# A change to a kernel

A Trainium2 kernel in Tile. Each change is traced through the code before it is run; then its result is given, and at the end why.

## The inputs

From the reference program:

~~~python
D_MODEL = 1024
BATCH = 1
SEQ = 256
DEPTH = 1
HEAD_DIM = 64
N_HEADS_DSA = (D_MODEL // 2) // HEAD_DIM
N_HEADS_MOBA = (D_MODEL // 2) // HEAD_DIM
W_DSA = N_HEADS_DSA * HEAD_DIM
W_MOBA = N_HEADS_MOBA * HEAD_DIM
N_IDX_HEADS = 4
IDX_DIM = 64
DSA_TOPK = 256
MOBA_BLOCK = 256
MOBA_TOPK = 3
D_FF = ((8 * D_MODEL // 3 + 255) // 256) * 256
D_PLE = 256
ROPE_THETA = 10000.0
EPS = 1e-6
DSA_Q_BLOCK = 128
MOBA_Q_BLOCK = 16
IN_SPLITS = (W_DSA, HEAD_DIM, HEAD_DIM, N_IDX_HEADS * IDX_DIM, IDX_DIM, N_IDX_HEADS,
             W_MOBA, W_MOBA, W_MOBA)
N_IN = sum(IN_SPLITS)
kernel_name = "hymba_dsa_moba_hybrid_layer"
_drawn_inputs = setup_inputs
def setup_inputs(seed: int = 0) -> dict:
    key = jax.random.key(seed)
    ks = jax.random.split(key, 16)
    f32 = jnp.float32
    nrm = lambda k, shape, fan_in: jax.random.normal(k, shape, f32) * (fan_in ** -0.5)
    gain = lambda k, n: 1.0 + 0.02 * jax.random.normal(k, (DEPTH, n), f32)
    return {
        "x": jax.random.normal(ks[0], (BATCH, SEQ, D_MODEL), f32),
        "p": jax.random.normal(ks[1], (DEPTH, BATCH, SEQ, D_PLE), f32),
        "g_attn": gain(ks[2], D_MODEL),
        "w_in": nrm(ks[3], (DEPTH, D_MODEL, N_IN), D_MODEL),
        "g_idx_k": gain(ks[4], IDX_DIM),
        "w_out": nrm(ks[5], (DEPTH, W_DSA + W_MOBA, D_MODEL), W_DSA + W_MOBA),
        "g_ffn": gain(ks[6], D_MODEL),
        "w_gate": nrm(ks[7], (DEPTH, D_MODEL, D_FF), D_MODEL),
        "w_up": nrm(ks[8], (DEPTH, D_MODEL, D_FF), D_MODEL),
        "w_down": nrm(ks[9], (DEPTH, D_FF, D_MODEL), D_FF),
        "g_ple": gain(ks[10], D_MODEL),
        "w_ple_gate": nrm(ks[11], (DEPTH, D_MODEL, D_MODEL), D_MODEL),
        "w_ple_proj": nrm(ks[12], (DEPTH, D_PLE, D_MODEL), D_PLE),
        "g_final": 1.0 + 0.02 * jax.random.normal(ks[13], (D_MODEL,), f32),
    }
def setup_inputs(seed=0):
    import zlib
    import numpy as np
    out = dict(_drawn_inputs(seed))
    spreads = {}
    factors = {'g_attn': 2.886, 'g_idx_k': 4.099, 'g_ffn': 4.084, 'g_ple': 8.0, 'g_final': 2.734}
    for name, (base, spread) in spreads.items():
        noise = np.random.default_rng([zlib.crc32(name.encode()), seed]).standard_normal(out[name].shape)
        drawn = base * np.exp(spread * noise) if base else spread * noise
        out[name] = __import__('jax').numpy.asarray(drawn.astype(out[name].dtype))
    for name, factor in factors.items():
        out[name] = (out[name] * factor).astype(out[name].dtype)
    return out
~~~

## The kernel

This version passes the check below.

~~~python
from contextlib import ExitStack
import concourse.bass as bass
import concourse.tile as tile
from concourse import mybir
from concourse.masks import make_identity
from concourse._compat import with_exitstack
F32 = mybir.dt.float32
F32R = mybir.dt.float32r
BF16 = mybir.dt.bfloat16
I32 = mybir.dt.int32
AF = mybir.ActivationFunctionType
ALU = mybir.AluOpType
AX = mybir.AxisListType
P = 128
D = 1024
KD = D // P
NT = 2
DFF = 2816
KF = DFF // P
NQ = 512
EPS = 1e-6
BIG = 1e30
NEG = -3.0e38
SENT = -3.3e38
TOPK = 64
LOOK = 3
WARM = 36
PF = {"g2": 0.375, "g3": 0.375, "g4": 0.25}
NS = 2
W0 = 452
AW = 1 + 256 + W0
URG = 100
IN_GROUPS = [(512, 964), (964, 1476), (1476, 1988), (1988, 2500), (0, 512)]
FF_BLOCKS = [(b * NQ, min(NQ, DFF - b * NQ)) for b in range((DFF + NQ - 1) // NQ)]
def _chunks():
    out = []
    order = [(1, k, 1) for k in range(NS)] + [(1, k, 2) for k in range(NS, KD, 2)]
    order += [(g, k, 4) for g in range(2, 5) for k in (0, 4)]
    out += [(f"g{g}", k, nk, IN_GROUPS[g][1] - IN_GROUPS[g][0], "w_in", IN_GROUPS[g][0]) for g, k, nk in order]
    out.append(("pp", 0, 2, D, "w_ple_proj", 0))
    out += [("wo", k0, 2, D, "w_out", 0) for k0 in (4, 6, 0, 2)]
    for b, (f0, fw) in enumerate(FF_BLOCKS):
        out += [(f"f{b}_{j}", k0, 4, fw, w, f0) for j, w in enumerate(("w_gate", "w_up")) for k0 in (0, 4)]
    out += [("wd", k0, 2, D, "w_down", 0) for k0 in range(0, KF, 2)]
    out += [(f"pg{c}", k0, 4, NQ, "w_ple_gate", c * NQ) for c in range(2) for k0 in (0, 4)]
    return out
CHUNKS = _chunks()
@with_exitstack
def layer_kernel(
    ctx: ExitStack,
    tc: tile.TileContext,
    xa: bass.AP,
    x: bass.AP,
    pT: bass.AP,
    w: bass.AP,
    g_k: bass.AP,
    g_ffn: bass.AP,
    g_ple: bass.AP,
    g_fin: bass.AP,
    cs: bass.AP,
    out: bass.AP,
):
    nc = tc.nc
    ctx.enter_context(tc.manual_schedule(engines={mybir.EngineType.PE}))
    cst = ctx.enter_context(tc.tile_pool(name="cst", bufs=1))
    wp = ctx.enter_context(tc.tile_pool(name="wp", bufs=3))
    act = ctx.enter_context(tc.tile_pool(name="act", bufs=1))
    sm = ctx.enter_context(tc.tile_pool(name="sm", bufs=2))
    ps_acc = ctx.enter_context(tc.tile_pool(name="ps_acc", bufs=4, space=bass.MemoryType.PSUM))
    ps_aux = ctx.enter_context(tc.tile_pool(name="ps_aux", bufs=4, space=bass.MemoryType.PSUM))
    def acc(name):
        return ps_acc.tile([P, NQ], F32, tag="acc", name=name)
    def aux(name):
        return ps_aux.tile([P, NQ], F32, tag="aux", name=name)
    chunks, off = [], 0
    for kind, k0, nk, width, _, _ in CHUNKS:
        n = P * nk * width
        chunks.append((kind, k0, w[off : off + n].rearrange("(p n) -> p n", p=P), nk, width))
        off += n
    index = {(c[0], c[1]): i for i, c in enumerate(chunks)}
    ready = {}
    state = {"hi": 0, "lo": 0}
    tiles = {}
    def load(upto):
        while state["hi"] <= min(upto, len(chunks) - 1):
            i = state["hi"]
            kind, k0, src, nk, cw = chunks[i]
            n = nk * cw
            if nk == 1:
                raw = a2.tile([P, n], F32, tag="pr", name=f"raw{i}", bufs=4)
            else:
                raw = wp.tile([P, 2048], F32, tag="raw", name=f"raw{i}")
            nc.sync.dma_start(raw[:, :n], src)
            if i == len(chunks) - 1:
                hi = state["ff"].tile([P, 2048], F32R, tag="hidH", name=f"hi{i}", bufs=1)
            elif nk == 1:
                hi = a2.tile([P, n], F32R, tag="rt2", name=f"hi{i}")
            else:
                hi = wp.tile([P, 2048], F32R, tag="hi", name=f"hi{i}")
            step = cw * max(1, min(nk, 1024 // cw))
            for o in range(0, n, step):
                nc.scalar.copy(hi[:, o : o + step], raw[:, o : o + step])
            tiles[i] = (raw, hi)
            state["hi"] += 1
    def split(upto):
        load(upto)
        while state["lo"] <= min(upto, len(chunks) - 1):
            i = state["lo"]
            kind, k0, src, nk, cw = chunks[i]
            n = nk * cw
            raw, hi = tiles.pop(i)
            if i == len(chunks) - 1:
                lo = state["ff"].tile([P, 2048], F32R, tag="hidL", name=f"lo{i}", bufs=1)
            elif nk == 1:
                lo = a2.tile([P, n], F32R, tag="r0", name=f"lo{i}")
            else:
                lo = wp.tile([P, 2048], F32R, tag="lo", name=f"lo{i}")
            step = cw * max(1, min(nk, 1024 // cw))
            np_ = int(PF.get(kind, 0) * n) // P * P
            if np_:
                nc.gpsimd.tensor_tensor(
                    lo[:, n - np_ : n], raw[:, n - np_ : n], hi[:, n - np_ : n].bitcast(F32), op=ALU.subtract
                )
            cuts = list(range(0, n - np_, step)) + [n - np_]
            for o, e in zip(cuts, cuts[1:]):
                nc.vector.tensor_tensor(
                    lo[:, o:e], raw[:, o:e], hi[:, o:e].bitcast(F32), op=ALU.subtract
                )
            ready[i] = (
                hi[:, :n].rearrange("p (k w) -> p k w", k=nk),
                lo[:, :n].rearrange("p (k w) -> p k w", k=nk),
            )
            state["lo"] += 1
    def need(kind, k0):
        i = index[(kind, k0)]
        load(i + LOOK)
        split(i)
        return ready[i]
    def mm3(ps, aH, aL, wH, wL, start, stop):
        nc.tensor.matmul(ps, aH, wH, start=start, stop=False)
        nc.tensor.matmul(ps, aH, wL, start=False, stop=False)
        nc.tensor.matmul(ps, aL, wH, start=False, stop=stop)
    def urgent():
        return tc.high_priority(offset=URG)
    def tsl(t):
        return slice(t * P, (t + 1) * P)
    def rsqrt(m, n, name):
        y = sm.tile([P, n], F32, tag=f"rs_y{n}", name=f"{name}_y", bufs=6)
        i = sm.tile([P, n], I32, tag=f"rs_i{n}", name=f"{name}_i")
        a = sm.tile([P, n], F32, tag=f"rs_a{n}", name=f"{name}_a")
        h = sm.tile([P, n], F32, tag=f"rs_h{n}", name=f"{name}_h")
        nc.vector.tensor_scalar(i, m.bitcast(I32), 1, None, op0=ALU.arith_shift_right)
        nc.vector.tensor_scalar(y.bitcast(I32), i, -1.0, float(0x5F3759DF), op0=ALU.mult, op1=ALU.add)
        nc.vector.tensor_scalar(h, m, -0.5, None, op0=ALU.mult)
        for _ in range(3):
            if n == 1:
                nc.vector.scalar_tensor_tensor(a, y, h, y, op0=ALU.mult, op1=ALU.mult)
            else:
                nc.vector.tensor_tensor(a, y, y, op=ALU.mult)
                nc.vector.tensor_tensor(a, a, h, op=ALU.mult)
            nc.vector.scalar_tensor_tensor(y, a, 1.5, y, op0=ALU.add, op1=ALU.mult)
        return y
    actx = ExitStack()
    at = actx.enter_context(tc.tile_pool(name="at", bufs=1))
    a2 = actx.enter_context(tc.tile_pool(name="a2", bufs=2))
    wz = wp.tile([P, P], BF16, tag="pTr", name="wz", bufs=1)
    nc.vector.memset(wz, 0.0)
    wps = aux("warm")
    for i in range(WARM):
        nc.tensor.matmul(wps[:, :P], wz, wz, start=i == 0, stop=i == WARM - 1)
    XH = act.tile([P, KD, 256], F32R, tag="XH", name="XH")
    XL = act.tile([P, KD, 256], F32R, tag="XL", name="XL")
    g0 = {}
    pair = {}
    def load_a(k):
        if k < NS:
            raw = a2.tile([P, AW], F32, tag="pT", name=f"a{k}", bufs=2)
            hi = a2.tile([P, W0], F32R, tag="lg", name=f"ahi{k}")
            lo = a2.tile([P, W0], F32R, tag="rel", name=f"alo{k}")
        else:
            if k % 2 == 0:
                pair["raw"] = wp.tile([P, 2048], F32, tag="raw", name=f"a{k}")
                pair["hi"] = wp.tile([P, 2048], F32R, tag="hi", name=f"ahi{k}")
                pair["lo"] = wp.tile([P, 2048], F32R, tag="lo", name=f"alo{k}")
            j = k % 2
            raw = pair["raw"][:, j * AW : (j + 1) * AW]
            hi = pair["hi"][:, j * W0 : (j + 1) * W0]
            lo = pair["lo"][:, j * W0 : (j + 1) * W0]
        nc.sync.dma_start(raw, xa[k * P * AW : (k + 1) * P * AW].rearrange("(p n) -> p n", p=P))
        gain, xk, wk = raw[:, 0:1], raw[:, 1:257], raw[:, 257:AW]
        nc.scalar.activation(XH[:, k, :], xk, AF.Copy, scale=gain)
        if k == 0:
            nc.vector.tensor_copy(hi, wk)
        else:
            nc.scalar.copy(hi, wk)
        nc.vector.scalar_tensor_tensor(
            XL[:, k, :], xk, gain, XH[:, k, :].bitcast(F32), op0=ALU.mult, op1=ALU.subtract
        )
        nc.vector.tensor_tensor(lo, wk, hi.bitcast(F32), op=ALU.subtract)
        g0[k] = (hi, lo)
    for k in range(KD):
        load_a(k)
        if k < NS:
            split(k)
    split(NS)
    h = act.tile([P, NT, D], F32, tag="h", name="h")
    nc.sync.dma_start(h, x)
    split(NS + 1)
    mm = sm.tile([P, 2 * NT], F32, tag="mm", name="mm")
    m_x = mm[:, 0:NT]
    ssx = sm.tile([P, NT], F32, tag="ssx", name="ssx")
    for t in range(NT):
        junk = wp.tile([P, D], BF16, tag="pTr", name=f"junk{t}", bufs=1)
        nc.scalar.activation(junk, h[:, t, :], AF.Square, accum_out=ssx[:, t : t + 1])
    split(NS + 2)
    load(NS + 3)
    cst_cs = cst.tile([P, NT, P], F32, tag="cs", name="cst_cs")
    nc.sync.dma_start(cst_cs, cs)
    gk = cst.tile([P, 64], F32, tag="gk", name="gk")
    nc.sync.dma_start(gk, g_k.partition_broadcast(P))
    ident = cst.tile([P, P], F32, tag="ident", name="ident")
    make_identity(nc, ident)
    ones = cst.tile([P, 1], F32, tag="ones", name="ones")
    nc.gpsimd.memset(ones, 1.0)
    with actx:
        cadd = at.tile([P, 256], F32, tag="cadd", name="cadd")
        init = at.tile([P, 256], F32, tag="init", name="init")
        for tl, fill in ((cadd, BIG), (init, NEG)):
            nc.gpsimd.memset(tl, 0.0)
            nc.gpsimd.affine_select(
                out=tl[:, P:256], in_=tl[:, P:256], pattern=[[-1, P]], compare_op=ALU.is_ge,
                fill=fill, base=0, channel_multiplier=1,
            )
        kcs = at.tile([P, NT, P], F32, tag="kcs", name="kcs")
        qcs = at.tile([P, NT, P], F32, tag="qcs", name="qcs")
        yH = act.tile([P, KD, 256], F32R, tag="yH", name="yH")
        yL = act.tile([P, KD, 256], F32R, tag="yL", name="yL")
        idxT = at.tile([P, 4, 256], F32, tag="idxT", name="idxT")
        qbT = at.tile([P, 4, 256], F32, tag="qbT", name="qbT")
        kbT = at.tile([P, 4, 256], F32, tag="kbT", name="kbT")
        qaT = at.tile([P, 4, 256], F32, tag="qaT", name="qaT")
        va = at.tile([P, NT, 64], F32, tag="va", name="va")
        vb = at.tile([P, NT, NQ], F32, tag="vb", name="vb")
        w4 = at.tile([P, NT, 4], F32, tag="w4", name="w4")
        dmask = at.tile([P, NT, 256], F32, tag="dmask", name="dmask")
        plan = {}
        def tick(*key):
            for f in plan.pop(key, ()):
                f()
        def piece(g, pss, k, ts):
            if g == 0:
                (wH, wL), r = g0[k], slice(None)
            else:
                c0 = max(c[1] for c in chunks if c[0] == f"g{g}" and c[1] <= k)
                wH, wL = need(f"g{g}", c0)
                wH, wL = wH[:, k - c0, :], wL[:, k - c0, :]
            width = wH.shape[1]
            for n, (aT, wT) in enumerate(((XH, wH), (XL, wH), (XH, wL)) if len(ts) > 1 else ((XH, wH), (XH, wL), (XL, wH))):
                for t in ts:
                    nc.tensor.matmul(
                        pss[t][:, :width], aT[:, k, tsl(t)], wT,
                        start=k == 0 and n == 0, stop=k == KD - 1 and n == 2,
                    )
        def group(g, pss, first=0):
            for i in range(first, KD):
                for k in (i - i % 2, i - i % 2 + 1):
                    piece(g, pss, k, (i % 2,))
                tick(f"g{g}", i)
        def rope(dst, src, tab, nh, name):
            t2 = a2.tile([P, 8, 64], F32, tag="rt2", name=f"{name}_t2")
            nc.vector.tensor_tensor(dst, src, tab[:, 0:64].unsqueeze(1).to_broadcast([P, nh, 64]), op=ALU.mult)
            nc.vector.tensor_tensor(
                t2[:, :nh, 0:32], src[:, :, 32:64], tab[:, 64:96].unsqueeze(1).to_broadcast([P, nh, 32]), op=ALU.mult
            )
            nc.vector.tensor_tensor(
                t2[:, :nh, 32:64], src[:, :, 0:32], tab[:, 96:128].unsqueeze(1).to_broadcast([P, nh, 32]), op=ALU.mult
            )
            nc.vector.tensor_tensor(dst, dst, t2[:, :nh, :], op=ALU.add)
        r0s = {}
        rxk = {}
        def rx_stats():
            nc.vector.tensor_scalar(m_x, ssx, 1.0 / D, EPS, op0=ALU.mult, op1=ALU.add)
            rx = rxk["rx"] = rsqrt(m_x, NT, "rx")
            for t in range(NT):
                nc.gpsimd.tensor_scalar(kcs[:, t, :], cst_cs[:, t, :], rx[:, t : t + 1], None, op0=ALU.mult)
                nc.gpsimd.tensor_scalar(
                    qcs[:, t, :], cst_cs[:, t, :], rx[:, t : t + 1], -0.125, op0=ALU.mult, op1=ALU.mult
                )
        def evac_g0(pss):
            mv = sm.tile([P, NT, 2], F32, tag="mv", name="mv", bufs=1)
            for t in range(NT):
                st = sm.tile([P, 6], F32, tag="st", name=f"st{t}")
                nc.vector.bn_stats(st, pss[t][:, 384:448])
                nc.vector.bn_aggr(mv[:, t, :], st)
            nc.vector.scalar_tensor_tensor(mm[:, NT : 2 * NT], m_x, EPS, mv[:, :, 1], op0=ALU.mult, op1=ALU.add)
            rx, sk = rxk["rx"], rsqrt(mm[:, NT : 2 * NT], NT, "sk")
            for t in range(NT):
                nc.scalar.activation(va[:, t, :], pss[t][:, 64:128], AF.Copy, scale=rx[:, t : t + 1])
                nc.vector.tensor_scalar(
                    w4[:, t, :], pss[t][:, 448:452], rx[:, t : t + 1], 0.0625, op0=ALU.mult, op1=ALU.mult
                )
            for t in range(NT):
                r0 = a2.tile([P, 8, 64], F32, tag="r0", name=f"r0_{t}")
                kn = sm.tile([P, 64], F32, tag="kn", name=f"kn{t}")
                kr = sm.tile([P, 64], F32, tag="kr", name=f"kr{t}")
                nc.vector.tensor_scalar(
                    kn, pss[t][:, 384:448], mv[:, t, 0:1], sk[:, t : t + 1], op0=ALU.subtract, op1=ALU.mult
                )
                nc.vector.tensor_tensor(kn, kn, gk, op=ALU.mult)
                rope(kr.unsqueeze(1), kn.unsqueeze(1), cst_cs[:, t, :], 1, f"ki{t}")
                nc.vector.tensor_copy(r0[:, 6:8, :], kr.unsqueeze(1).to_broadcast([P, 2, 64]))
                rope(r0[:, 0:6, :], pss[t][:, 0:384].rearrange("p (h d) -> p h d", d=64), kcs[:, t, :], 6, f"r0{t}")
                nc.vector.tensor_copy(r0[:, 1, :], r0[:, 0, :])
                r0s[t] = r0
        def transpose4(src, dstT, t, name):
            pt = aux(name)
            for b in range(4):
                nc.tensor.transpose(pt[:, b * P : (b + 1) * P], src[:, b * P : (b + 1) * P], ident)
            with urgent():
                nc.scalar.copy(dstT[:, :, tsl(t)], pt.rearrange("p (b n) -> p b n", b=4))
        def tp_idx(t):
            transpose4(r0s[t].rearrange("p h d -> p (h d)"), idxT, t, f"tidx{t}")
        ropes = {}
        def evac_rope(g, pss, tabs, name):
            for t in range(NT):
                r = a2.tile([P, 8, 64], F32, tag="r0", name=f"{name}{t}")
                rope(r, pss[t].rearrange("p (h d) -> p h d", d=64), tabs[:, t, :], 8, f"{name}{t}")
                ropes[(g, t)] = r
        def tp_rope(g, t, dstT):
            transpose4(ropes[(g, t)].rearrange("p h d -> p (h d)"), dstT, t, f"tr{g}{t}")
        scores = {}
        def qk_idx(t):
            n = (t + 1) * P
            s = scores[t] = a2.tile([P, 256], F32, tag="score", name=f"score{t}")
            off = 256 - n
            rels = []
            for e in range(2):
                ps = aux(f"qki{t}_{e}")
                r = slice(64 * e, 64 * e + 64)
                for i in range(2):
                    nc.tensor.matmul(
                        ps[:, i * n : (i + 1) * n], idxT[r, 1 + i, tsl(t)], idxT[r, 3, 0:n], start=True, stop=True
                    )
                rel = a2.tile([P, NQ], F32, tag="rel", name=f"rel{t}_{e}")
                nc.scalar.activation(rel[:, : 2 * n], ps[:, : 2 * n], AF.Relu)
                rels.append(rel)
            for hd in range(4):
                i = hd // 2
                prev = init[:, off:256] if hd == 0 else s[:, :n]
                nc.vector.scalar_tensor_tensor(
                    s[:, :n], rels[hd % 2][:, i * n : (i + 1) * n], w4[:, t, hd : hd + 1], prev, op0=ALU.mult, op1=ALU.add
                )
        def topk(t):
            n = (t + 1) * P
            off = 256 - n
            s = scores[t]
            m8 = sm.tile([P, 8], F32, tag="m8", name=f"m8_{t}")
            for _ in range(TOPK // 8):
                nc.vector.max(m8, s[:, :n])
                nc.vector.match_replace(s[:, :n], m8, s[:, :n], SENT)
            nc.vector.tensor_scalar(dmask[:, t, :n], s[:, :n], -3.2e38, BIG, op0=ALU.is_gt, op1=ALU.mult)
            nc.vector.tensor_tensor(dmask[:, t, :n], dmask[:, t, :n], cadd[:, off:256], op=ALU.max)
        class Unit:
            def __init__(self, kind, t, h0):
                self.kind, self.t, self.h0 = kind, t, h0
                self.n = (t + 1) * P
                self.nb = NQ // self.n
                self.name = f"{kind}{t}{h0}"
            def qk(self):
                t, n, nb = self.t, self.n, self.nb
                nh = 2 * nb
                pss = [aux(f"qk_{self.name}{e}") for e in range(2)]
                for i in range(nb):
                    for e in range(2):
                        r = slice(64 * e, 64 * e + 64)
                        pair = self.h0 // 2 + i
                        if self.kind == "a":
                            q, k = qaT[r, pair, tsl(t)], idxT[r, 0, 0:n]
                        else:
                            q, k = qbT[r, pair, tsl(t)], kbT[r, pair, 0:n]
                        nc.tensor.matmul(pss[e][:, i * n : (i + 1) * n], q, k, start=True, stop=True)
                mask = dmask[:, t, :n] if self.kind == "a" else cadd[:, 256 - n : 256]
                self.pr = []
                mn = sm.tile([P, 8], F32, tag="mn", name=f"mn_{self.name}", bufs=3)
                su = sm.tile([P, 8], F32, tag="su", name=f"su_{self.name}", bufs=3)
                rc = sm.tile([P, 8], F32, tag="rc", name=f"rc_{self.name}", bufs=3)
                for e in range(2):
                    ps = pss[e]
                    lg = a2.tile([P, NQ], F32, tag="lg", name=f"lg_{self.name}{e}")
                    pr = a2.tile([P, NQ], F32, tag="pr", name=f"pr_{self.name}{e}", bufs=4)
                    for i in range(nb):
                        sl = slice(i * n, (i + 1) * n)
                        j = e * nb + i
                        nc.vector.tensor_tensor_reduce(
                            lg[:, sl], ps[:, sl], mask, 1.0, 3.0e38, ALU.add, ALU.min, mn[:, j : j + 1]
                        )
                    for i in range(nb):
                        sl = slice(i * n, (i + 1) * n)
                        j = e * nb + i
                        nc.scalar.activation(
                            pr[:, sl], lg[:, sl], AF.Exp, bias=mn[:, j : j + 1], scale=-1.0, accum_out=su[:, j : j + 1]
                        )
                    je = slice(e * nb, (e + 1) * nb)
                    nc.vector.reciprocal(rc[:, je], su[:, je])
                    for i in range(nb):
                        sl = slice(i * n, (i + 1) * n)
                        j = e * nb + i
                        nc.vector.tensor_scalar(pr[:, sl], pr[:, sl], rc[:, j : j + 1], None, op0=ALU.mult)
                    self.pr.append(pr)
                self.pT = a2.tile([P, 2, NQ], F32, tag="pT", name=f"pT_{self.name}", bufs=2)
            def tp(self, e):
                pt = aux(f"pt_{self.name}{e}")
                for b in range(4):
                    nc.tensor.transpose(pt[:, b * P : (b + 1) * P], self.pr[e][:, b * P : (b + 1) * P], ident)
                with urgent():
                    nc.scalar.copy(self.pT[:, e, :], pt)
            def pv(self):
                t, nb = self.t, self.nb
                ns = t + 1
                pv = aux(f"pv_{self.name}")
                for i in range(nb):
                    for s in range(ns):
                        for e in range(2):
                            hd = self.h0 + 2 * i + e
                            v = va[:, s, :] if self.kind == "a" else vb[:, s, hd * 64 : (hd + 1) * 64]
                            b = i * ns + s
                            nc.tensor.matmul(
                                pv[64 * e : 64 * e + 64, i * P : (i + 1) * P],
                                v, self.pT[:, e, b * P : (b + 1) * P], start=s == 0, stop=s == ns - 1,
                            )
                k0 = (0 if self.kind == "a" else 4) + self.h0 // 2
                src = pv[:, : nb * P].rearrange("p (k n) -> p k n", k=nb)
                with urgent():
                    nc.scalar.copy(yH[:, k0 : k0 + nb, tsl(t)], src)
                    nc.vector.tensor_tensor(
                        yL[:, k0 : k0 + nb, tsl(t)], src, yH[:, k0 : k0 + nb, tsl(t)].bitcast(F32), op=ALU.subtract
                    )
        B = [Unit("b", t, h0) for t, h0 in ((0, 0), (1, 0), (1, 4))]
        A = [Unit("a", t, h0) for t, h0 in ((0, 0), (1, 0), (1, 4))]
        def at_tick(key, *fs):
            plan.setdefault(key, []).extend(fs)
        def tp(u, e):
            return lambda: u.tp(e)
        at_tick(("g2", 3), lambda: tp_idx(0))
        at_tick(("g2", 4), lambda: tp_idx(1))
        at_tick(("g2", 5), lambda: qk_idx(0))
        at_tick(("g2", 6), lambda: qk_idx(1))
        at_tick(("g2", 7), lambda: tp_rope(1, 0, qbT))
        at_tick(("g3", 0), lambda: tp_rope(1, 1, qbT))
        at_tick(("g3", 3), lambda: tp_rope(2, 0, kbT))
        at_tick(("g3", 4), lambda: tp_rope(2, 1, kbT))
        at_tick(("g3", 5), B[0].qk)
        at_tick(("g3", 7), B[1].qk)
        at_tick(("g4", 0), tp(B[0], 0))
        at_tick(("g4", 1), tp(B[0], 1))
        at_tick(("g4", 3), B[0].pv)
        at_tick(("g4", 3), B[2].qk)
        at_tick(("g4", 4), lambda: topk(0))
        at_tick(("g4", 7), lambda: topk(1))
        at_tick(("g4", 4), tp(B[1], 0))
        at_tick(("g4", 5), tp(B[1], 1))
        at_tick(("g4", 7), B[1].pv)
        at_tick(("pp", 0), tp(B[2], 0))
        at_tick(("pp", 1), tp(B[2], 1))
        at_tick(("pp", 2), lambda: tp_rope(4, 0, qaT))
        at_tick(("pp", 3), B[2].pv, lambda: tp_rope(4, 1, qaT))
        at_tick(("wb", 0), A[0].qk)
        at_tick(("wb", 2), A[1].qk)
        at_tick(("wb", 3), tp(A[0], 0))
        at_tick(("wb", 4), tp(A[0], 1))
        at_tick(("wb", 5), A[0].pv, A[2].qk)
        at_tick(("wb", 6), tp(A[1], 0))
        at_tick(("wb", 7), tp(A[1], 1))
        at_tick(("wa", 0), A[1].pv, tp(A[2], 0))
        at_tick(("wa", 1), tp(A[2], 1))
        at_tick(("wa", 2), A[2].pv)
        p0 = [aux(f"g0_{t}") for t in range(NT)]
        p1 = [acc(f"g1_{t}") for t in range(NT)]
        for k in range(KD):
            piece(0, p0, k, range(NT))
            if k < NS:
                piece(1, p1, k, range(NT))
        rx_stats()
        split(NS + 4)
        split(NS + 5)
        evac_g0(p0)
        group(1, p1, NS)
        rx = rxk["rx"]
        evac_rope(1, p1, qcs, "qb")
        p2 = [acc(f"g2_{t}") for t in range(NT)]
        group(2, p2)
        evac_rope(2, p2, kcs, "kb")
        p3 = [acc(f"g3_{t}") for t in range(NT)]
        group(3, p3)
        for t in range(NT):
            nc.scalar.activation(vb[:, t, :], p3[t], AF.Copy, scale=rx[:, t : t + 1])
        p4 = [acc(f"g4_{t}") for t in range(NT)]
        group(4, p4)
        evac_rope(4, p4, qcs, "qa")
        pp = act.tile([P, NT, D], F32, tag="pp", name="pp")
        pTr = wp.tile([P, 512], F32, tag="pTr", name="pTr", bufs=1)
        pTH = wp.tile([P, 2, 256], F32R, tag="pTH", name="pTH", bufs=1)
        pTL = wp.tile([P, 2, 256], F32R, tag="pTL", name="pTL", bufs=1)
        nc.sync.dma_start(pTr, pT)
        nc.scalar.copy(pTH.rearrange("p k n -> p (k n)"), pTr)
        nc.vector.tensor_tensor(
            pTL.rearrange("p k n -> p (k n)"), pTr, pTH.rearrange("p k n -> p (k n)").bitcast(F32), op=ALU.subtract
        )
        for t in range(NT):
            for c in range(2):
                ps = acc(f"pp{t}{c}")
                wH, wL = need("pp", 0)
                cc = slice(c * NQ, (c + 1) * NQ)
                for k in range(2):
                    mm3(ps, pTH[:, k, tsl(t)], pTL[:, k, tsl(t)], wH[:, k, cc], wL[:, k, cc], k == 0, k == 1)
                nc.scalar.copy(pp[:, t, cc], ps)
                tick("pp", 2 * t + c)
        po = {(t, c): acc(f"wo{t}{c}") for t in range(NT) for c in range(2)}
        def wo_mms(kk, t, c):
            wH, wL = need("wo", kk - kk % 2)
            cc = slice(c * NQ, (c + 1) * NQ)
            mm3(po[(t, c)], yH[:, kk, tsl(t)], yL[:, kk, tsl(t)], wH[:, kk % 2, cc], wL[:, kk % 2, cc], kk == 4, kk == 3)
        for kk in (4, 5, 6, 7):
            for t in range(NT):
                for c in range(2):
                    wo_mms(kk, t, c)
                tick("wb", 2 * (kk - 4) + t)
        i = 0
        for c in range(2):
            for kk in range(4):
                wo_mms(kk, 0, c)
                if kk % 2:
                    tick("wa", i)
                    i += 1
    gB = {}
    for nm, g in (("ffn", g_ffn), ("ple", g_ple), ("fin", g_fin)):
        gB[nm] = act.tile([P, D], F32, tag="gB", name=f"gB{nm}", bufs=2)
        nc.sync.dma_start(gB[nm], g.partition_broadcast(P))
    ff = state["ff"] = ctx.enter_context(tc.tile_pool(name="ff", bufs=2))
    hgs = {}
    def pre(t, c, g, ps):
        cc = slice(c * NQ, (c + 1) * NQ)
        with urgent():
            nc.vector.tensor_tensor(h[:, t, cc], h[:, t, cc], ps, op=ALU.add)
        hg = act.tile([P, NQ], F32, tag="hg", name=f"hg_{g}{t}{c}", bufs=3)
        with urgent():
            nc.vector.tensor_tensor(hg, h[:, t, cc], gB[g][:, cc], op=ALU.mult)
        hgs[(t, c)] = hg
    def trn(t, c, XHn, XLn, name):
        hg = hgs[(t, c)]
        pt = aux(f"ht_{name}{t}{c}")
        for b in range(4):
            nc.tensor.transpose(pt[:, b * P : (b + 1) * P], hg[:, b * P : (b + 1) * P], ident)
        pv = pt.rearrange("p (b n) -> p b n", b=4)
        kk = slice(4 * c, 4 * c + 4)
        with urgent():
            nc.scalar.copy(XHn[:, kk, tsl(t)], pv)
            nc.vector.tensor_tensor(XLn[:, kk, tsl(t)], pv, XHn[:, kk, tsl(t)].bitcast(F32), op=ALU.subtract)
    FH = act.tile([P, KD, 256], F32R, tag="XH", name="FH")
    FL = act.tile([P, KD, 256], F32R, tag="XL", name="FL")
    for c in range(2):
        pre(0, c, "ffn", po[(0, c)])
    for kk in range(4):
        wo_mms(kk, 1, 0)
    trn(0, 0, FH, FL, "f")
    pre(1, 0, "ffn", po[(1, 0)])
    for kk in range(4):
        wo_mms(kk, 1, 1)
        if kk == 1:
            trn(0, 1, FH, FL, "f")
    pre(1, 1, "ffn", po[(1, 1)])
    def rstd_h(t, name):
        s1 = sm.tile([P, 1], F32, tag="ss1", name=f"ss_{name}{t}")
        m1 = sm.tile([P, 1], F32, tag="m1", name=f"m_{name}{t}")
        sqt = ff.tile([P, D], BF16, tag="sqt", name=f"sq_{name}{t}", bufs=1)
        nc.scalar.activation(sqt, h[:, t, :], AF.Square, accum_out=s1)
        nc.vector.tensor_scalar(m1, s1, 1.0 / D, EPS, op0=ALU.mult, op1=ALU.add)
        return rsqrt(m1, 1, f"{name}{t}")
    hidH = ff.tile([P, KF, 256], F32R, tag="hidH", name="hidH", bufs=1)
    hidL = ff.tile([P, KF, 256], F32R, tag="hidL", name="hidL", bufs=1)
    rf = {0: rstd_h(0, "f")}
    def hid_T(b, t, hid, w):
        nb = w // P
        pt = aux(f"hidt{b}{t}")
        for i in range(nb):
            nc.tensor.transpose(pt[:, i * P : (i + 1) * P], hid[:, i * P : (i + 1) * P], ident)
        pv = pt[:, :w].rearrange("p (b n) -> p b n", b=nb)
        kk = slice(4 * b, 4 * b + nb)
        nc.scalar.copy(hidH[:, kk, tsl(t)], pv)
        nc.vector.tensor_tensor(hidL[:, kk, tsl(t)], pv, hidH[:, kk, tsl(t)].bitcast(F32), op=ALU.subtract)
    pend = []
    for b, (f0, w) in enumerate(FF_BLOCKS):
        pgu = {}
        for j in range(2):
            for t in range(NT):
                ps = acc(f"ff{b}{t}{j}")
                for k in range(KD):
                    wH, wL = need(f"f{b}_{j}", k - k % 4)
                    mm3(
                        ps[:, :w], FH[:, k, tsl(t)], FL[:, k, tsl(t)], wH[:, k % 4, :], wL[:, k % 4, :],
                        k == 0, k == KD - 1,
                    )
                    if (b, j, t) == (0, 0, 0) and k in (4, 7):
                        trn(1, int(k == 7), FH, FL, "f")
                pgu[(j, t)] = ps
                if b == 0 and (j, t) == (0, 0):
                    rf[1] = rstd_h(1, "f")
                if pend:
                    hid_T(*pend.pop(0))
                if j == 0:
                    sg = ff.tile([P, NQ], F32, tag="sg", name=f"sg{b}{t}", bufs=3)
                    nc.scalar.activation(sg[:, :w], ps[:, :w], AF.Silu, scale=rf[t])
                    pgu[("s", t)] = sg
                else:
                    hid = ff.tile([P, NQ], F32, tag="hid", name=f"hid{b}{t}", bufs=3)
                    nc.vector.scalar_tensor_tensor(
                        hid[:, :w], ps[:, :w], rf[t], pgu[("s", t)][:, :w], op0=ALU.mult, op1=ALU.mult
                    )
                    pend.append((b, t, hid, w))
    pd = {(t, c): acc(f"wd{t}{c}") for t in range(NT) for c in range(2)}
    TAILK = KF - 4
    def wd_mms(k, t, c):
        wH, wL = need("wd", k - k % 2)
        cc = slice(c * NQ, (c + 1) * NQ)
        mm3(pd[(t, c)], hidH[:, k, tsl(t)], hidL[:, k, tsl(t)], wH[:, k % 2, cc], wL[:, k % 2, cc], k == 0, k == KF - 1)
    for k in range(TAILK):
        for t in range(NT):
            for c in range(2):
                wd_mms(k, t, c)
        if k == 4:
            hid_T(*pend.pop(0))
    UH = act.tile([P, KD, 256], F32R, tag="XH", name="UH")
    UL = act.tile([P, KD, 256], F32R, tag="XL", name="UL")
    for t in range(NT):
        for c in range(2):
            for k in range(TAILK, KF):
                wd_mms(k, t, c)
                if (t, c, k) == (1, 1, TAILK + 1):
                    trn(0, 1, UH, UL, "u")
            pre(t, c, "ple", pd[(t, c)])
            if (t, c) == (1, 0):
                trn(0, 0, UH, UL, "u")
    ru = {0: rstd_h(0, "u")}
    def ple_mms(t, c, ps, o, w, hook=None):
        for k in range(KD):
            wH, wL = need(f"pg{c}", k - k % 4)
            mm3(
                ps[:, :w], UH[:, k, tsl(t)], UL[:, k, tsl(t)], wH[:, k % 4, o : o + w], wL[:, k % 4, o : o + w],
                k == 0, k == KD - 1,
            )
            if hook:
                hook(k)
    def ple_evac(t, f0, w, ps, prev):
        cc = slice(f0, f0 + w)
        sg = ff.tile([P, NQ], F32, tag="sg", name=f"sgp{t}{f0}", bufs=3)
        nc.scalar.activation(sg[:, :w], ps[:, :w], AF.Sigmoid, scale=ru[t])
        nc.vector.tensor_tensor(sg[:, :w], sg[:, :w], pp[:, t, cc], op=ALU.mult)
        nc.vector.tensor_tensor(h[:, t, cc], h[:, t, cc], sg[:, :w], op=ALU.add)
        sqt = ff.tile([P, NQ], F32, tag="hid", name=f"sq_o{t}{f0}", bufs=3)
        s3 = sm.tile([P, 1], F32, tag="s3", name=f"s3{t}{f0}")
        if prev is None:
            nc.scalar.activation(sqt[:, :w], h[:, t, cc], AF.Square, accum_out=s3)
        else:
            nc.vector.tensor_tensor_reduce(
                sqt[:, :w], h[:, t, cc], h[:, t, cc], 1.0, prev, ALU.mult, ALU.add, s3
            )
        if not (t == 1 and f0 >= NQ):
            nc.gpsimd.tensor_tensor(h[:, t, cc], h[:, t, cc], gB["fin"][:, cc], op=ALU.mult)
        return s3
    def hook(k):
        if k in (4, 7):
            trn(1, int(k == 7), UH, UL, "u")
    eps = cst.tile([P, 1], F32, tag="eps", name="eps")
    nc.gpsimd.memset(eps, EPS)
    ps = acc("pg00")
    ple_mms(0, 0, ps, 0, NQ, hook)
    ru[1] = rstd_h(1, "u")
    sp = ple_evac(0, 0, NQ, ps, None)
    ps = acc("pg01")
    ple_mms(0, 1, ps, 0, NQ)
    sp = ple_evac(0, NQ, NQ, ps, sp)
    s0 = sp
    ps = acc("pg10")
    ple_mms(1, 0, ps, 0, NQ)
    with tc.manual_schedule(engines={mybir.EngineType.PE, mybir.EngineType.Activation, mybir.EngineType.DVE}):
        sp = ple_evac(1, 0, NQ, ps, None)
        m = sm.tile([P, 1], F32, tag="m3", name="m30")
        nc.vector.tensor_scalar(m, s0, 1.0 / D, EPS, op0=ALU.mult, op1=ALU.add)
        r = rsqrt(m, 1, "o0")
        for j in range(2):
            ps = acc(f"pg11{j}")
            ple_mms(1, 1, ps, j * 256, 256)
            sp = ple_evac(1, NQ + j * 256, 256, ps, sp)
            if j == 0:
                for a in (0, NQ):
                    nc.scalar.activation(h[:, 0, a : a + NQ], h[:, 0, a : a + NQ], AF.Copy, scale=r)
                    nc.sync.dma_start(out[tsl(0), a : a + NQ], h[:, 0, a : a + NQ])
        rt = sm.tile([P, 1], F32, tag="m3", name="rt")
        nc.scalar.activation(rt, sp, AF.Sqrt, bias=eps, scale=1.0 / D)
        r = sm.tile([P, 1], F32, tag="m3r", name="r1")
        nc.vector.reciprocal(r, rt)
        nc.vector.scalar_tensor_tensor(h[:, 1, NQ:], h[:, 1, NQ:], r, gB["fin"][:, NQ:], op0=ALU.mult, op1=ALU.mult)
        nc.sync.dma_start(out[tsl(1), NQ:], h[:, 1, NQ:])
        nc.scalar.activation(h[:, 1, :NQ], h[:, 1, :NQ], AF.Copy, scale=r)
        nc.scalar.dma_start(out[tsl(1), :NQ], h[:, 1, :NQ])
_INS = ["xa", "x", "pT", "w", "g_k", "g_ffn", "g_ple", "g_fin", "cs"]
_OUTS = [((256, D), "float32")]
def _tables():
    import numpy as np
    inv = (np.float64(10000.0) ** (-np.arange(32) / 32)).astype(np.float32)
    ang = (np.arange(256, dtype=np.float32)[:, None] * inv[None, :]).astype(np.float64)
    c, s = np.cos(ang).astype(np.float32), np.sin(ang).astype(np.float32)
    tab = np.concatenate([c, c, -s, s], axis=1)
    return np.ascontiguousarray(tab.reshape(2, P, P).transpose(1, 0, 2))
def _pack(inputs):
    import numpy as np
    a = {k: np.asarray(v) for k, v in inputs.items()}
    def rows(w):
        return np.ascontiguousarray(w.reshape(-1, P, w.shape[-1]).transpose(1, 0, 2))
    xT = a["x"][0].T.reshape(KD, P, 256)
    gT = a["g_attn"][0].reshape(KD, P, 1)
    w0 = a["w_in"][0][:, IN_GROUPS[0][0] : IN_GROUPS[0][1]].reshape(KD, P, W0)
    flat = [
        rows(a[name][0][k0 * P : (k0 + nk) * P, c0 : c0 + width]).ravel() for _, k0, nk, width, name, c0 in CHUNKS
    ]
    return {
        "xa": np.ascontiguousarray(np.concatenate([gT, xT, w0], axis=2)).ravel(),
        "x": rows(a["x"][0]),
        "pT": rows(np.ascontiguousarray(a["p"][0, 0].T)).reshape(P, -1),
        "w": np.concatenate(flat),
        "g_k": a["g_idx_k"][0],
        "g_ffn": a["g_ffn"][0],
        "g_ple": a["g_ple"][0],
        "g_fin": a["g_final"],
        "cs": _tables(),
    }
def kernel(**inputs):
    import numpy as _np
    import concourse.bacc as _bacc
    import concourse.tile as _tile
    from concourse import mybir as _mybir
    from concourse.bass_utils import run_bass_kernel_spmd as _run
    packed = _pack(inputs)
    nc = _bacc.Bacc("TRN2", target_bir_lowering=False, num_devices=1)
    arrays, args = {}, []
    for name in _INS:
        a = _np.ascontiguousarray(packed[name])
        arrays[f"in_{name}_dram"] = a
        args.append(nc.dram_tensor(f"in_{name}_dram", a.shape, _mybir.dt.from_np(a.dtype), kind="ExternalInput").ap())
    for i, (shape, dtype) in enumerate(_OUTS):
        dt = _mybir.dt.from_np(_np.dtype(dtype))
        args.append(nc.dram_tensor(f"out_{i}_dram", shape, dt, kind="ExternalOutput").ap())
    with _tile.TileContext(nc) as tc:
        layer_kernel(tc, *args)
    r = _run(nc, [arrays], core_ids=[0])
    return r.results[0]["out_0_dram"].reshape(1, 256, D)
~~~

## The check

Each version is built for the chip and then run in the instruction-level simulator with its race detector on. The run must end, and the outputs must be finite and agree with the reference within bounds. A version can fail by a data race, a semaphore race, a deadlock, NaN or inf, wrong values, a read of memory that it has not written, or a refusal by the build. The simulator fills memory that was never written with NaN and refuses most reads of bytes that still belong to an earlier tile. Tile gives a tile its slot at its first write; tiles of one tag take their slots in the order in which the code first writes them, while other ready work may be reordered; a deadlock over slots is found when the kernel is built.

## Change 1, to the kernel above

~~~diff
--- before.py
+++ after.py
@@ -25,7 +25,6 @@
 TOPK = 64
 LOOK = 3
 WARM = 36
-PF = {"g2": 0.375, "g3": 0.375, "g4": 0.25}
 NS = 2
 W0 = 452
 AW = 1 + 256 + W0
@@ -116,13 +115,8 @@
             else:
                 lo = wp.tile([P, 2048], F32R, tag="lo", name=f"lo{i}")
             step = cw * max(1, min(nk, 1024 // cw))
-            np_ = int(PF.get(kind, 0) * n) // P * P
-            if np_:
-                nc.gpsimd.tensor_tensor(
-                    lo[:, n - np_ : n], raw[:, n - np_ : n], hi[:, n - np_ : n].bitcast(F32), op=ALU.subtract
-                )
-            cuts = list(range(0, n - np_, step)) + [n - np_]
-            for o, e in zip(cuts, cuts[1:]):
+            for o in range(0, n, step):
+                e = o + step
                 nc.vector.tensor_tensor(
                     lo[:, o:e], raw[:, o:e], hi[:, o:e].bitcast(F32), op=ALU.subtract
                 )
@@ -202,22 +196,20 @@
         load_a(k)
         if k < NS:
             split(k)
-    split(NS)
+    split(NS + 2)
     h = act.tile([P, NT, D], F32, tag="h", name="h")
     nc.sync.dma_start(h, x)
-    split(NS + 1)
+    cst_cs = cst.tile([P, NT, P], F32, tag="cs", name="cst_cs")
+    nc.sync.dma_start(cst_cs, cs)
+    gk = cst.tile([P, 64], F32, tag="gk", name="gk")
+    nc.sync.dma_start(gk, g_k.partition_broadcast(P))
     mm = sm.tile([P, 2 * NT], F32, tag="mm", name="mm")
     m_x = mm[:, 0:NT]
     ssx = sm.tile([P, NT], F32, tag="ssx", name="ssx")
     for t in range(NT):
         junk = wp.tile([P, D], BF16, tag="pTr", name=f"junk{t}", bufs=1)
         nc.scalar.activation(junk, h[:, t, :], AF.Square, accum_out=ssx[:, t : t + 1])
-    split(NS + 2)
     load(NS + 3)
-    cst_cs = cst.tile([P, NT, P], F32, tag="cs", name="cst_cs")
-    nc.sync.dma_start(cst_cs, cs)
-    gk = cst.tile([P, 64], F32, tag="gk", name="gk")
-    nc.sync.dma_start(gk, g_k.partition_broadcast(P))
     ident = cst.tile([P, P], F32, tag="ident", name="ident")
     make_identity(nc, ident)
     ones = cst.tile([P, 1], F32, tag="ones", name="ones")
@@ -278,23 +270,23 @@
             nc.vector.tensor_tensor(dst, dst, t2[:, :nh, :], op=ALU.add)
         r0s = {}
         rxk = {}
-        def rx_stats():
-            nc.vector.tensor_scalar(m_x, ssx, 1.0 / D, EPS, op0=ALU.mult, op1=ALU.add)
-            rx = rxk["rx"] = rsqrt(m_x, NT, "rx")
-            for t in range(NT):
-                nc.gpsimd.tensor_scalar(kcs[:, t, :], cst_cs[:, t, :], rx[:, t : t + 1], None, op0=ALU.mult)
-                nc.gpsimd.tensor_scalar(
-                    qcs[:, t, :], cst_cs[:, t, :], rx[:, t : t + 1], -0.125, op0=ALU.mult, op1=ALU.mult
-                )
         def evac_g0(pss):
             mv = sm.tile([P, NT, 2], F32, tag="mv", name="mv", bufs=1)
             for t in range(NT):
                 st = sm.tile([P, 6], F32, tag="st", name=f"st{t}")
                 nc.vector.bn_stats(st, pss[t][:, 384:448])
                 nc.vector.bn_aggr(mv[:, t, :], st)
+            nc.vector.tensor_scalar(m_x, ssx, 1.0 / D, EPS, op0=ALU.mult, op1=ALU.add)
             nc.vector.scalar_tensor_tensor(mm[:, NT : 2 * NT], m_x, EPS, mv[:, :, 1], op0=ALU.mult, op1=ALU.add)
-            rx, sk = rxk["rx"], rsqrt(mm[:, NT : 2 * NT], NT, "sk")
+            rr = rsqrt(mm, 2 * NT, "rx")
+            rx, sk = rr[:, 0:NT], rr[:, NT : 2 * NT]
+            rq = sm.tile([P, NT], F32, tag="rq", name="rq", bufs=1)
+            nc.vector.tensor_scalar(rq, rx, -0.125, None, op0=ALU.mult)
+            rxk["rx"] = rx
             for t in range(NT):
+                nc.scalar.activation(kcs[:, t, :], cst_cs[:, t, :], AF.Copy, scale=rx[:, t : t + 1])
+            for t in range(NT):
+                nc.scalar.activation(qcs[:, t, :], cst_cs[:, t, :], AF.Copy, scale=rq[:, t : t + 1])
                 nc.scalar.activation(va[:, t, :], pss[t][:, 64:128], AF.Copy, scale=rx[:, t : t + 1])
                 nc.vector.tensor_scalar(
                     w4[:, t, :], pss[t][:, 448:452], rx[:, t : t + 1], 0.0625, op0=ALU.mult, op1=ALU.mult
@@ -302,13 +294,11 @@
             for t in range(NT):
                 r0 = a2.tile([P, 8, 64], F32, tag="r0", name=f"r0_{t}")
                 kn = sm.tile([P, 64], F32, tag="kn", name=f"kn{t}")
-                kr = sm.tile([P, 64], F32, tag="kr", name=f"kr{t}")
                 nc.vector.tensor_scalar(
                     kn, pss[t][:, 384:448], mv[:, t, 0:1], sk[:, t : t + 1], op0=ALU.subtract, op1=ALU.mult
                 )
                 nc.vector.tensor_tensor(kn, kn, gk, op=ALU.mult)
-                rope(kr.unsqueeze(1), kn.unsqueeze(1), cst_cs[:, t, :], 1, f"ki{t}")
-                nc.vector.tensor_copy(r0[:, 6:8, :], kr.unsqueeze(1).to_broadcast([P, 2, 64]))
+                rope(r0[:, 6:8, :], kn.unsqueeze(1).to_broadcast([P, 2, 64]), cst_cs[:, t, :], 2, f"ki{t}")
                 rope(r0[:, 0:6, :], pss[t][:, 0:384].rearrange("p (h d) -> p h d", d=64), kcs[:, t, :], 6, f"r0{t}")
                 nc.vector.tensor_copy(r0[:, 1, :], r0[:, 0, :])
                 r0s[t] = r0
@@ -402,10 +392,8 @@
                         )
                     je = slice(e * nb, (e + 1) * nb)
                     nc.vector.reciprocal(rc[:, je], su[:, je])
-                    for i in range(nb):
-                        sl = slice(i * n, (i + 1) * n)
-                        j = e * nb + i
-                        nc.vector.tensor_scalar(pr[:, sl], pr[:, sl], rc[:, j : j + 1], None, op0=ALU.mult)
+                    p3 = pr.rearrange("p (i n) -> p i n", i=nb)
+                    nc.vector.tensor_tensor(p3, p3, rc[:, je].unsqueeze(2).to_broadcast([P, nb, n]), op=ALU.mult)
                     self.pr.append(pr)
                 self.pT = a2.tile([P, 2, NQ], F32, tag="pT", name=f"pT_{self.name}", bufs=2)
             def tp(self, e):
@@ -441,29 +429,26 @@
             plan.setdefault(key, []).extend(fs)
         def tp(u, e):
             return lambda: u.tp(e)
-        at_tick(("g2", 3), lambda: tp_idx(0))
-        at_tick(("g2", 4), lambda: tp_idx(1))
-        at_tick(("g2", 5), lambda: qk_idx(0))
-        at_tick(("g2", 6), lambda: qk_idx(1))
-        at_tick(("g2", 7), lambda: tp_rope(1, 0, qbT))
-        at_tick(("g3", 0), lambda: tp_rope(1, 1, qbT))
-        at_tick(("g3", 3), lambda: tp_rope(2, 0, kbT))
-        at_tick(("g3", 4), lambda: tp_rope(2, 1, kbT))
-        at_tick(("g3", 5), B[0].qk)
-        at_tick(("g3", 7), B[1].qk)
-        at_tick(("g4", 0), tp(B[0], 0))
-        at_tick(("g4", 1), tp(B[0], 1))
-        at_tick(("g4", 3), B[0].pv)
-        at_tick(("g4", 3), B[2].qk)
-        at_tick(("g4", 4), lambda: topk(0))
-        at_tick(("g4", 7), lambda: topk(1))
-        at_tick(("g4", 4), tp(B[1], 0))
-        at_tick(("g4", 5), tp(B[1], 1))
-        at_tick(("g4", 7), B[1].pv)
-        at_tick(("pp", 0), tp(B[2], 0))
-        at_tick(("pp", 1), tp(B[2], 1))
-        at_tick(("pp", 2), lambda: tp_rope(4, 0, qaT))
-        at_tick(("pp", 3), B[2].pv, lambda: tp_rope(4, 1, qaT))
+        at_tick(("g3", 0), lambda: tp_idx(0))
+        at_tick(("g3", 1), lambda: tp_idx(1))
+        at_tick(("g3", 2), lambda: tp_rope(1, 0, qbT))
+        at_tick(("g3", 3), lambda: tp_rope(1, 1, qbT))
+        at_tick(("g3", 4), lambda: qk_idx(0))
+        at_tick(("g3", 5), lambda: qk_idx(1))
+        at_tick(("g3", 7), lambda: tp_rope(2, 0, kbT))
+        at_tick(("g4", 0), lambda: tp_rope(2, 1, kbT))
+        at_tick(("g4", 1), B[0].qk)
+        at_tick(("g4", 3), B[1].qk)
+        at_tick(("g4", 5), tp(B[0], 0))
+        at_tick(("g4", 6), tp(B[0], 1))
+        at_tick(("g4", 6), B[2].qk)
+        at_tick(("g4", 7), lambda: topk(0), B[0].pv)
+        at_tick(("pp", 0), tp(B[1], 0))
+        at_tick(("pp", 0), lambda: topk(1))
+        at_tick(("pp", 1), tp(B[1], 1))
+        at_tick(("pp", 2), B[1].pv, tp(B[2], 0))
+        at_tick(("pp", 3), tp(B[2], 1), lambda: tp_rope(4, 0, qaT))
+        at_tick(("wb", 0), B[2].pv, lambda: tp_rope(4, 1, qaT))
         at_tick(("wb", 0), A[0].qk)
         at_tick(("wb", 2), A[1].qk)
         at_tick(("wb", 3), tp(A[0], 0))
@@ -480,10 +465,9 @@
             piece(0, p0, k, range(NT))
             if k < NS:
                 piece(1, p1, k, range(NT))
-        rx_stats()
+        split(NS + 3)
+        evac_g0(p0)
         split(NS + 4)
-        split(NS + 5)
-        evac_g0(p0)
         group(1, p1, NS)
         rx = rxk["rx"]
         evac_rope(1, p1, qcs, "qb")
~~~

### Trace

1. Hunks in order.
   - `PF` removed; `split` loses its gpsimd share, so every `lo` is written on DVE in `step` pieces.
   - `split(NS + 2)` now precedes the load of `h`; the `cs` and `gk` loads move earlier.
   - `rx_stats` is folded into `evac_g0`: one `rsqrt(mm, 2 * NT, "rx")`, a new `rq`, and `kcs`/`qcs` written on ACT.
   - `kr` removed; the rope writes `r0[:, 6:8, :]` from a broadcast `kn`.
   - The softmax scale becomes one `tensor_tensor` over a 3-D view of `pr`.
   - Ticks are moved: `tp_idx` from ("g2", 3) and ("g2", 4) to ("g3", 0) and ("g3", 1); `tp_rope(1, ...)` to ("g3", 2) and ("g3", 3); the rest also later. Tags touched include `r0`, `acc`, `aux`.
   - `split(NS + 3)` before `evac_g0(p0)`, `split(NS + 4)` after it.

2. `split` pieces. Does `e = o + step` pass `n`? For chunk 0, nk=1 and cw=512: step = 512·max(1, min(1, 2)) = 512, n=512, one trip. For nk=2, cw=512: step 1024, n=1024, one trip. For nk=4: step 1024, n=2048, trips at 0 and 1024. For FF block 5, cw=256: step = 256·4 = 1024, n=1024. For cw=1024, nk=2: step 1024, n=2048. Every n is a multiple of step, so `lo` is fully written and nothing overruns.

3. Prologue order. Chunks 2, 3, 4 are g1 at k=2, 4, 6. Their `hi`/`lo` slots in `wp` (bufs=3) were those of pairs k=2, 4, 6, which group 0's matmuls release. Of the weights, group 0's PE stream reads only `g0` and chunks 0 and 1, so it does not wait on chunks 2 to 4. `split(NS + 3)` writes lo5 into lo2's slot, released by `group(1, p1, NS)`, whose matmuls need nothing from `evac_g0`; DVE is outside `manual_schedule` here, so `evac_g0` can go ahead of it. Closed.

4. `evac_g0` values. `m_x = mm[:, 0:NT]` is written by the moved `tensor_scalar`; `mm[:, NT:2*NT]` by the `scalar_tensor_tensor`. All four columns are written before `rsqrt(mm, 4)` reads them. `y` is [P,4], and `rx` and `sk` are its halves. Old qcs was cs·rx·(-0.125); new is cs·rq with rq = -0.125·rx: the same value. `rx` is later read for `vb`; tag `rs_y4` has no other user. Closed.

5. Rope into `r0[:, 6:8, :]`. src is [P,2,64] with step 0 in the middle, and the table slice is broadcast to nh=2. `t2[:, :2, ...]` is written over 0:32 and 32:64, then added. Heads 6 and 7 both receive the rotated key, as the old copy gave. SBUF inputs all start at partition 0. The softmax view with i=nb, n=256 or 128 covers nb·n = 512 and matches the `rc[:, je]` broadcast; `p3` is local to `qk`, so the outer `p3` is untouched. Closed.

6. Slots of tag `r0` (pool `a2`, bufs=2). First writes in code order: lo0, lo1 (nk==1 chunks), r0_0, r0_1, qb0, qb1, kb0, kb1, qa0, qa1. lo0 and lo1 are last read by `piece(1, p1, k, ...)` for k=0, 1, so r0_0 and r0_1 get slots. qb0 needs r0_0 or r0_1 released. Their last readers are the transposes of `tp_idx`: `transpose4(r0s[t]...)`. Those are now traced at `at_tick(("g3", 0), lambda: tp_idx(0))` and ("g3", 1).

7. Slots of tag `acc` (bufs=4). First writes: g1_0, g1_1, g2_0, g2_1, g3_0, g3_1. The first four fill the tag. The fifth needs a released one. Who releases g1_0? Its reader is `rope(r, pss[t]..., tabs...)` in `evac_rope(1, p1, qcs, "qb")`, whose first instruction, `nc.vector.tensor_tensor(dst, src, ...)`, writes qb0. Thus g1_0's reads cannot finish before qb0 has an `r0` slot, and g1_1 needs qb1 likewise.

8. Can g2_0 or g2_1 be freed instead? Their readers write kb0 and kb1, which follow qb0 and qb1 in the same `r0` tag. They are first written in code order, so they are behind the same wait.

9. Position on PE. The kernel enters `tc.manual_schedule(engines={mybir.EngineType.PE})`, so PE instructions keep the order in which the code issues them. In `group(3, p3)`, trip i=0 runs:
   - `piece(g, pss, 0, (0,))`, then `piece(g, pss, 1, (0,))`, which write g3_0;
   - then `tick("g3", 0)`, which issues `tp_idx(0)`.

   So the first write of g3_0 stands before the transposes of r0_0. Does any earlier tick issue them? No ("g1", i) or ("g2", i) entry remains in `plan`, so group 2's ticks issue nothing.

10. The cycle is: matmul into g3_0 waits for an `acc` slot; that waits for the reads of g1_0 (or a later acc tile) by the qb0 rope; qb0 waits for an `r0` slot; that waits for `tp_idx`'s transposes; those wait on PE behind the matmul into g3_0. Reordering DVE or ACT does not break it, because no other instruction releases either slot.

11. Cross-check against the old plan: `tp_idx(0)` at ("g2", 3) and `tp_idx(1)` at ("g2", 4) were issued in group 2, whose g2_0 and g2_1 took the third and fourth `acc` slots and waited for nobody. That freed both `r0` slots before group 3 asked for a fifth `acc` tile. Moving them into group 3 removes exactly this. For group 4, old g4_0 could take the slot of g2_0, read through kb0, which needed `tp_rope(1, 0)` at ("g2", 7): also earlier on PE.

12. A second instance follows the same form. g4_1 is first written in trip i=1 of group 4. It can take the slot of g2_1, read through kb1, which needs qb1 released by `tp_rope(1, 1)` at ("g3", 3). That one is satisfied. For qa0 and qa1, the need is kb0 and kb1 released by ("g3", 7) and ("g4", 0); both precede the end of group 4. Only the g3_0 cycle is closed.

13. Weighing. Numeric and operand changes all close. The slot cycle over `acc` and `r0` depends on the ropes' reads, PE's fixed order, the code order of first writes within a tag and the two tag counts, so it holds on every schedule, and a deadlock over slots is found when the kernel is built, before any value exists. The forecast is a deadlock at the first matmul of group 3.

Verdict before the run: it deadlocks (chance of passing: 3 in 100).

### Result

The version deadlocked.

~~~text
DeadlockException: Deadlock detected!
Tile qb0_434 (needed by I-436, InstTensorTensor from kernel.py::263) is waiting for a slot of tag 'r0' of pool 'a2' (bufs=2); all of that tag's slots are held by r0_0_355, r0_1_370.
Tile g3_0_518 (needed by I-528, InstMatmult from kernel.py::252) is waiting for a slot of tag 'acc' of pool 'ps_acc' (bufs=4); all of that tag's slots are held by g1_0_255, g1_1_256, g2_0_446, g2_1_447.
Tile hi10_522 (needed by I-523, InstTensorCopy from kernel.py::101) is waiting for a slot of tag 'hi' of pool 'wp' (bufs=3); all of that tag's slots are held by hi7_419, hi8_450, hi9_479.
Tile raw13_750 (needed by I-751, InstDMACopy from kernel.py::92) is waiting for a slot of tag 'raw' of pool 'wp' (bufs=3); all of that tag's slots are held by raw10_520, raw11_576, raw12_648.
Tile gBfin_1259 (needed by I-1260, InstDMACopy from kernel.py::522) is waiting for a slot of tag 'gB' of pool 'act' (bufs=2); all of that tag's slots are held by gBffn_1255, gBple_1257.
If the tiles on a line above must be live at the same time, raise bufs= for their tag or give some of them another tag.
  line 737, in kernel: with _tile.TileContext(nc) as tc:
~~~

## Trying a fix

Step 10 found this cycle: `qb0_434` waits for tag 'r0' held by `r0_0_355` and `r0_1_370`, while `g3_0_518` waits for the four 'acc' slots. One repair is to put both `tp_idx` calls on PE before group 3; group 2's last two ticks keep them late.

~~~diff
--- before.py
+++ after.py
@@ -430,6 +430,6 @@
         def tp(u, e):
             return lambda: u.tp(e)
-        at_tick(("g3", 0), lambda: tp_idx(0))
-        at_tick(("g3", 1), lambda: tp_idx(1))
+        at_tick(("g2", 6), lambda: tp_idx(0))
+        at_tick(("g2", 7), lambda: tp_idx(1))
         at_tick(("g3", 2), lambda: tp_rope(1, 0, qbT))
         at_tick(("g3", 3), lambda: tp_rope(1, 1, qbT))
~~~

Both `r0` slots are now freed on PE before group 3, so the qb ropes can read g1_0 and g1_1 and release them. The rope transposes at ("g3", 2) and ("g3", 3) then free slots for kb0 and kb1 before group 4. The `pr` and `pT` releases also precede their next uses. No tile is added; the remaining risk is a hidden fault in the change's rewritten `evac_g0` or softmax scaling, which the deadlocked build never ran. Chance of passing: 90 in 100.

The patched version passed the check.

The run confirms that freeing both `r0` slots from group 2 removes the deadlock and that the rest of the change passes; the patched version was not run on a chip. The patch cures the fault for the check and gives up part of the delay of the two `tp_idx` calls, each of which issues four transposes. "both `tp_idx` calls on PE before group 3" is more than is needed: `tp_idx(1)` at ("g3", 0) would still precede g3_1's first matmul, untested.

## Why change 1 failed

The deciding rule is that slots of one tag are given at first write, in code order; it comes from the check's description. The fixed PE order comes from `manual_schedule` in the code, and `group` issues its pieces before `tick`. Before the change, the group 2 ticks released `r0` ahead of the fifth `acc` tile.

On a chip. The build stops while the instructions are being ordered, so no program exists and nothing reaches a chip.

The trace in hindsight. Steps 6 to 10 decided it, with step 9 placing the g3_0 matmul before `tp_idx(0)`. Step 12's last sentence, that only the g3_0 cycle is closed, is false.

Step 12 is right that group 4 closes no cycle but misses g3_1. Trip i=1 of group 3 writes g3_1 before `tick("g3", 1)` issues `tp_idx(1)`; g3_1 needs g1_1 read out, that read needs qb1, and qb1 needs the slot of r0_1. Moving only `tp_idx(0)` back would thus leave a second cycle of the same form; the patched version moves both.

The value checks of steps 4 and 5 could not be tested by the failing build. The patched version keeps those lines and passes.

To carry over. When an instruction that frees a slot is moved later on an engine with fixed order, list the first writes of each tag in code order and check that no instruction now ahead of it on that engine waits, through any chain of slots and readers, for the slot that it frees.
